# Layer-1 attention loop: second-half DVE work of q casts, z gating and output evacuation moved one trip later, with earlier weight casts

A Trainium2 kernel in Tile, reviewed for correctness before it was run.

## The reference

~~~python
import jax, jax.numpy as jnp
from jax import lax
import numpy as np
D_MODEL = 2048
BATCH = 1
SEQ = 256
DEPTH = 2
GRID_W = 64
CTX_LEN = 256
N_MIXERS = 3
EXPAND = 2
D_BRANCH = EXPAND * D_MODEL
FNET_GROUPS = 16
FNET_GROUP_DIM = D_BRANCH // FNET_GROUPS
ATTN_HEAD_DIM = 64
ATTN_Q_HEADS = D_BRANCH // ATTN_HEAD_DIM
ATTN_KV_HEADS = 8
ATTN_GROUP = ATTN_Q_HEADS // ATTN_KV_HEADS
WINDOW = 128
ATTN_BLOCK = 128
ROPE_BASE = 10000.0
GMLP_CHUNK = 128
GMLP_GROUPS = 16
GMLP_GROUP_DIM = D_BRANCH // GMLP_GROUPS
EPS = 1e-6
NEG_INF = -1e30
kernel_name = 'hybrid_fnet_swa_gmlp_prefix_dit'
def _rmsnorm(x, g):
    x32 = x.astype(jnp.float32)
    y = x32 * lax.rsqrt(jnp.mean(x32 * x32, axis=-1, keepdims=True) + EPS)
    return (y * g.astype(jnp.float32)).astype(x.dtype)
def _layernorm(x, g, b):
    x32 = x.astype(jnp.float32)
    mu = jnp.mean(x32, axis=-1, keepdims=True)
    var = jnp.mean(jnp.square(x32 - mu), axis=-1, keepdims=True)
    y = (x32 - mu) * lax.rsqrt(var + EPS)
    return (y * g.astype(jnp.float32) + b.astype(jnp.float32)).astype(x.dtype)
def _rope_half(xp, pos):
    nf = xp.shape[-1] // 2
    inv = ROPE_BASE ** (-jnp.arange(nf, dtype=jnp.float32) / nf)
    ang = pos[:, None] * inv[None, :]
    cos = jnp.cos(ang)[None, :, None, :]
    sin = jnp.sin(ang)[None, :, None, :]
    x1, x2 = xp[..., :nf], xp[..., nf:]
    return jnp.concatenate([x1 * cos - x2 * sin, x1 * sin + x2 * cos], axis=-1)
def _axial_rope(x, rows, cols):
    half = x.shape[-1] // 2
    x32 = x.astype(jnp.float32)
    out = jnp.concatenate([_rope_half(x32[..., :half], rows), _rope_half(x32[..., half:], cols)], axis=-1)
    return out.astype(x.dtype)
def _fourier_branch(h, w_in, w_mix):
    b, n, _ = h.shape
    u, z = jnp.split(h @ w_in, 2, axis=-1)
    ug = u.reshape(b, n, FNET_GROUPS, FNET_GROUP_DIM).astype(jnp.float32)
    f = jnp.fft.fft2(ug, axes=(1, 3), norm='ortho').real.astype(h.dtype)
    f = jnp.einsum('bngc,gcd->bngd', f, w_mix).reshape(b, n, D_BRANCH)
    return f * jax.nn.silu(z)
def _gmlp_branch(h, w_in, w_s, b_s, ln_g, ln_b):
    b, n, _ = h.shape
    uv, z = jnp.split(h @ w_in, [2 * D_BRANCH], axis=-1)
    u, v = jnp.split(jax.nn.gelu(uv), 2, axis=-1)
    v = _layernorm(v, ln_g, ln_b)
    vc = v.reshape(b, n // GMLP_CHUNK, GMLP_CHUNK, GMLP_GROUPS, GMLP_GROUP_DIM)
    s = jnp.einsum('gst,bktgc->bksgc', w_s, vc) + b_s.T[:, :, None]
    return u * s.reshape(b, n, D_BRANCH) * jax.nn.silu(z)
def _attend_with_sink(q, k, v, sink, mask=None):
    s = jnp.einsum('bqhgd,bkhd->bhgqk', q, k).astype(jnp.float32) * (ATTN_HEAD_DIM ** -0.5)
    if mask is not None:
        s = jnp.where(mask, s, NEG_INF)
    sk = jnp.broadcast_to(sink.astype(jnp.float32)[None, :, :, None, None], s.shape[:-1] + (1,))
    p = jax.nn.softmax(jnp.concatenate([s, sk], axis=-1), axis=-1)[..., :-1]
    return jnp.einsum('bhgqk,bkhd->bqhgd', p.astype(v.dtype), v)
def _attention_branch(h, hc, w_in, sink, rows, cols, need_ctx):
    b, n, _ = h.shape
    lc = hc.shape[1]
    kvw = ATTN_KV_HEADS * ATTN_HEAD_DIM
    q, k, v, z = jnp.split(h @ w_in, [D_BRANCH, D_BRANCH + kvw, D_BRANCH + 2 * kvw], axis=-1)
    kc, vc = jnp.split(hc @ w_in[:, D_BRANCH:D_BRANCH + 2 * kvw], 2, axis=-1)
    kc = kc.reshape(b, lc, ATTN_KV_HEADS, ATTN_HEAD_DIM)
    vc = vc.reshape(b, lc, ATTN_KV_HEADS, ATTN_HEAD_DIM)
    sink = sink.reshape(ATTN_KV_HEADS, ATTN_GROUP)
    q = _axial_rope(q.reshape(b, n, ATTN_Q_HEADS, ATTN_HEAD_DIM), rows, cols)
    k = _axial_rope(k.reshape(b, n, ATTN_KV_HEADS, ATTN_HEAD_DIM), rows, cols)
    v = v.reshape(b, n, ATTN_KV_HEADS, ATTN_HEAD_DIM)
    nb = n // ATTN_BLOCK
    qb = q.reshape(b, nb, ATTN_BLOCK, ATTN_KV_HEADS, ATTN_GROUP, ATTN_HEAD_DIM)
    def band(t):
        tp = jnp.pad(t, ((0, 0), (ATTN_BLOCK, ATTN_BLOCK), (0, 0), (0, 0)))
        tp = tp.reshape(b, nb + 2, ATTN_BLOCK, ATTN_KV_HEADS, ATTN_HEAD_DIM)
        return jnp.concatenate([tp[:, :-2], tp[:, 1:-1], tp[:, 2:]], axis=2)
    kw, vw = band(k), band(v)
    q_off = jnp.arange(ATTN_BLOCK)
    k_off = jnp.arange(3 * ATTN_BLOCK) - ATTN_BLOCK
    ctx_mask = jnp.ones((ATTN_BLOCK, lc), dtype=bool)
    def block(args):
        qi, ki, vi, blk = args
        qpos = blk * ATTN_BLOCK + q_off
        kpos = blk * ATTN_BLOCK + k_off
        valid = (jnp.abs(qpos[:, None] - kpos[None, :]) <= WINDOW) & ((kpos >= 0) & (kpos < n))[None, :]
        mask = jnp.concatenate([valid, ctx_mask], axis=1)
        keys = jnp.concatenate([ki, kc], axis=1)
        vals = jnp.concatenate([vi, vc], axis=1)
        return _attend_with_sink(qi, keys, vals, sink, mask)
    o = lax.map(block, (jnp.moveaxis(qb, 1, 0), jnp.moveaxis(kw, 1, 0), jnp.moveaxis(vw, 1, 0), jnp.arange(nb)))
    y = jnp.moveaxis(o, 0, 1).reshape(b, n, D_BRANCH) * jax.nn.silu(z)
    if not need_ctx:
        return y, None
    qc = (hc @ w_in[:, :D_BRANCH]).reshape(b, lc, ATTN_KV_HEADS, ATTN_GROUP, ATTN_HEAD_DIM)
    zc = hc @ w_in[:, D_BRANCH + 2 * kvw:]
    oc = _attend_with_sink(qc, kc, vc, sink).reshape(b, lc, D_BRANCH)
    return y, oc * jax.nn.silu(zc)
def setup_inputs(seed: int = 0) -> dict:
    key = jax.random.key(seed)
    ks = jax.random.split(key, 18)
    n_of = [len(range(m, DEPTH, N_MIXERS)) for m in range(N_MIXERS)]
    kvw2 = 2 * ATTN_KV_HEADS * ATTN_HEAD_DIM
    def nrm(k, shape, s):
        return jax.random.normal(k, shape, jnp.float32) * s
    return {
        'x': nrm(ks[0], (BATCH, SEQ, D_MODEL), 1.0),
        'c': nrm(ks[1], (BATCH, D_MODEL), 1.0),
        'ctx': nrm(ks[2], (BATCH, CTX_LEN, D_MODEL), 1.0),
        'c_ctx': nrm(ks[3], (D_MODEL,), 1.0),
        'norm_g': 1.0 + nrm(ks[4], (DEPTH, D_MODEL), 0.02),
        'ada_w': nrm(ks[5], (DEPTH, D_MODEL, 3 * D_MODEL), 0.5 * D_MODEL ** -0.5),
        'ada_b': nrm(ks[6], (DEPTH, 3 * D_MODEL), 0.02),
        'w_out': nrm(ks[7], (DEPTH, D_BRANCH, D_MODEL), D_BRANCH ** -0.5),
        'fnet_w_in': nrm(ks[8], (n_of[0], D_MODEL, 2 * D_BRANCH), D_MODEL ** -0.5),
        'fnet_w_mix': nrm(ks[9], (n_of[0], FNET_GROUPS, FNET_GROUP_DIM, FNET_GROUP_DIM), FNET_GROUP_DIM ** -0.5),
        'attn_w_in': nrm(ks[10], (n_of[1], D_MODEL, 2 * D_BRANCH + kvw2), D_MODEL ** -0.5),
        'attn_sink': nrm(ks[11], (n_of[1], ATTN_Q_HEADS), 0.5),
        'gmlp_w_in': nrm(ks[12], (n_of[2], D_MODEL, 3 * D_BRANCH), D_MODEL ** -0.5),
        'gmlp_w_s': nrm(ks[13], (n_of[2], GMLP_GROUPS, GMLP_CHUNK, GMLP_CHUNK), GMLP_CHUNK ** -0.5),
        'gmlp_b_s': 1.0 + nrm(ks[14], (n_of[2], GMLP_GROUPS, GMLP_CHUNK), 0.02),
        'gmlp_ln_g': 1.0 + nrm(ks[15], (n_of[2], D_BRANCH), 0.02),
        'gmlp_ln_b': nrm(ks[16], (n_of[2], D_BRANCH), 0.02),
        'final_g': 1.0 + nrm(ks[17], (D_MODEL,), 0.02),
    }
def reference(x, c, ctx, c_ctx, norm_g, ada_w, ada_b, w_out, fnet_w_in, fnet_w_mix, attn_w_in, attn_sink,
              gmlp_w_in, gmlp_w_s, gmlp_b_s, gmlp_ln_g, gmlp_ln_b, final_g):
    n = x.shape[1]
    ROWS = n // GRID_W
    rows = jnp.repeat(jnp.arange(ROWS, dtype=jnp.float32), GRID_W)
    cols = jnp.tile(jnp.arange(GRID_W, dtype=jnp.float32), ROWS)
    xc = ctx
    for i in range(DEPTH):
        kind, j = i % N_MIXERS, i // N_MIXERS
        need_ctx = i < DEPTH - 1
        shift, scale, gate = jnp.split((jax.nn.silu(c) @ ada_w[i] + ada_b[i])[:, None, :], 3, axis=-1)
        h = _rmsnorm(x, norm_g[i]) * (1 + scale) + shift
        hc = None
        if need_ctx or kind == 1:
            shift_c, scale_c, gate_c = jnp.split(jax.nn.silu(c_ctx) @ ada_w[i] + ada_b[i], 3)
            hc = _rmsnorm(xc, norm_g[i]) * (1 + scale_c) + shift_c
        if kind == 0:
            y = _fourier_branch(h, fnet_w_in[j], fnet_w_mix[j])
            yc = _fourier_branch(hc, fnet_w_in[j], fnet_w_mix[j]) if need_ctx else None
        elif kind == 1:
            y, yc = _attention_branch(h, hc, attn_w_in[j], attn_sink[j], rows, cols, need_ctx)
        else:
            y = _gmlp_branch(h, gmlp_w_in[j], gmlp_w_s[j], gmlp_b_s[j], gmlp_ln_g[j], gmlp_ln_b[j])
            yc = (_gmlp_branch(hc, gmlp_w_in[j], gmlp_w_s[j], gmlp_b_s[j], gmlp_ln_g[j], gmlp_ln_b[j])
                  if need_ctx else None)
        x = x + gate * (y @ w_out[i])
        if need_ctx:
            xc = xc + gate_c * (yc @ w_out[i])
    return _rmsnorm(x, final_g)
_drawn_inputs = setup_inputs
def setup_inputs(seed=0):
    import zlib
    import numpy as np
    out = dict(_drawn_inputs(seed))
    spreads = {}
    factors = {'ctx': 4.084, 'norm_g': 8.0, 'ada_b': 4.499, 'attn_sink': 8.0, 'final_g': 2.823}
    for name, (base, spread) in spreads.items():
        noise = np.random.default_rng([zlib.crc32(name.encode()), seed]).standard_normal(out[name].shape)
        drawn = base * np.exp(spread * noise) if base else spread * noise
        out[name] = __import__('jax').numpy.asarray(drawn.astype(out[name].dtype))
    for name, factor in factors.items():
        out[name] = (out[name] * factor).astype(out[name].dtype)
    return out
~~~

## The kernel before

This version passed the check below.

Parts that the change does not touch are left out, as marked.

~~~python
from contextlib import ExitStack, nullcontext
import numpy as np
import concourse.bass as bass
import concourse.tile as tile
from concourse import mybir
from concourse._compat import with_exitstack
from concourse.masks import make_identity
F32 = mybir.dt.float32
F32R = mybir.dt.float32r
AF = mybir.ActivationFunctionType
ALU = mybir.AluOpType
AX = mybir.AxisListType
P = 128
D = 2048
KT = D // P
DB = 4096
NB = DB // P
N = 256
G = 16
GD = 256
NE = 6
EPS = 1e-6
@with_exitstack
def tile_dit(ctx: ExitStack, tc: tile.TileContext, a: dict, out: bass.AP):
    nc = tc.nc
    V, S, PE, GP = nc.vector, nc.scalar, nc.tensor, nc.gpsimd
    const = ctx.enter_context(tc.tile_pool(name="const", bufs=1))
    rawp = ctx.enter_context(tc.tile_pool(name="raw", bufs=3))
    wsp = ctx.enter_context(tc.tile_pool(name="ws", bufs=6))
    actp = ctx.enter_context(tc.tile_pool(name="act", bufs=20))
    pp = ctx.enter_context(tc.tile_pool(name="ps", bufs=8, space=bass.MemoryType.PSUM))
    dram = ctx.enter_context(tc.tile_pool(name="dram", bufs=1, space=bass.MemoryType.DRAM))
    def psum():
        return pp.tile([P, 512], F32, tag="ps", name="ps")
    def raw(src, q=None):
        t = rawp.tile([P, D], F32, tag="raw", name="raw")
# ... lines 37 to 40 left out
    def act(dt=F32):
        return actp.tile([P, 512], dt, tag="act", name="act")
    def cload(name, shape, q=None, pool=const):
        t = pool.tile(shape, F32, tag=name, name=name)
        (q or nc.gpsimd).dma_start(t, a[name])
        return t
    def split(h, l, src):
        S.copy(h, src)
        V.tensor_tensor(l, src, h.bitcast(F32), op=ALU.subtract)
    def ws(name, dt=F32):
        return wsp.tile([P, 1024], dt, tag="ws", name=name)
    def half_split(t, i):
        h, l = ws("wh", F32R), ws("wl", F32R)
        cast[0] = S.copy(h, t[:, i * 1024 : (i + 1) * 1024]).ins
        V.tensor_tensor(l, t[:, i * 1024 : (i + 1) * 1024], h.bitcast(F32), op=ALU.subtract)
        return h, l
    cast = [None]
# ... lines 58 to 63 left out
    epsd = const.tile([P, 1], F32, name="epsd")
# ... lines 65 to 74 left out
    ident = const.tile([P, P], F32, name="ident")
    make_identity(nc, ident)
    ones = const.tile([P, 1], F32, name="ones")
    GP.memset(ones, 1.0)
    mhalf = const.tile([P, 4], F32, name="mhalf")
    GP.memset(mhalf, -0.5)
    def bcast_rows(r4, dst):
        o = psum()
        for t in range(4):
            PE.matmul(o[:, t * P : (t + 1) * P], r4[:, t : t + 1].broadcast_to([P, P]), ident, start=True, stop=True)
        S.copy(dst, o)
    gs0 = const.tile([P, KT, 2], F32, name="gs0")
    sh0 = const.tile([P, KT, 2], F32, name="sh0")
    gt0 = const.tile([P, KT, 2], F32, name="gt0")
    gs1 = const.tile([P, KT, 2], F32, name="gs1")
    sh1 = const.tile([P, KT, 2], F32, name="sh1")
    gt1 = const.tile([P, KT, 1], F32, name="gt1")
# ... lines 92 to 95 left out
    root_set = const.tile([P, 1], F32, name="root_set")
    S.activation(root_set, epsd, AF.Sqrt)
    sel = const.tile([P, 2], F32, name="sel")
    V.tensor_reduce(sel, ident.rearrange("p (c s) -> p s c", s=32)[:, 0:2, :], axis=AX.X, op=ALU.add)
    def load_uh(g, kh, ld=raw):
        v = ld(a["wu"][g, kh])[:, : 8 * 2 * 127].rearrange("p (k s c) -> p k s c", k=8, s=2)
        m = wsp.tile([P, 8, 127], F32, tag="ws", name="wm")
        V.tensor_tensor(m, v[:, :, 0, :], v[:, :, 1, :], op=ALU.subtract)
        V.tensor_tensor(v[:, :, 0, :], v[:, :, 0, :], v[:, :, 1, :], op=ALU.add)
        return v[:, :, 0, :], m
    def wf(name, dt=F32):
        return wfp.tile([P, 1024], dt, tag="wf", name=name)
# ... lines 108 to 114 left out
    def raw_u(src):
# ... lines 116 to 118 left out
        t = rawu.tile([P, D], F32, tag="rawu", name="rawu")
# ... lines 120 to 125 left out
    adap = lay0.enter_context(tc.tile_pool(name="ada", bufs=1))
    hxp = lay0.enter_context(tc.tile_pool(name="hx", bufs=14))
    c32 = adap.tile([P, KT, 32], F32, name="c32")
# ... lines 129 to 131 left out
    def hxt(dt=F32):
        return hxp.tile([P, 512], dt, tag="hx", name="hx")
    def h_tile(k):
        return hxt(F32R) if k in outer else act(F32R)
    r_bc = adap.tile([P, 512], F32, name="r_bc")
# ... lines 137 to 140 left out
    sx = sta.enter_context(tc.tile_pool(name="sx", reuse_waits="tile", bufs=1))
    zd = [dram.tile([P, 512], F32, name=f"zd{b}") for b in range(NE)]
    wu0 = []
    with tc.tile_pool(name="st", reuse_waits="tile", bufs=1, side="right") as st, ExitStack() as sts:
        dm = sx.tile([P, 2, N], F32, name="dm")
        ss = st.tile([P, 4, 4], F32, name="ss")
        rr = st.tile([P, 4], F32, name="rr")
        f0 = st.tile([P, KT, 2], F32, name="f0")
        sh16 = st.tile([P, KT, 2], F32, name="sh16")
# ... lines 150 to 152 left out
        def raw_st(src):
            n = ring[0] % ring[1]
            ring[0] += 1
            if n < 3:
                t = rawp.tile([P, D], F32, tag="raw", name="raw")
            elif n < 5:
                t = st.tile([P, D], F32, tag="raw2", name="raw2", bufs=2)
            else:
                t = r3[0].tile([P, D], F32, tag="raw3", name="raw3")
            load(t[:, : src.shape[-1]], src)
            return t
        def load(dst, src):
            with tc.issue_after(last_dma[0]) if last_dma[0] else nullcontext():
                last_dma[0] = nc.sync.dma_start(dst, src).ins
        extp = []
        def ext(dt=F32):
            return extp[0].tile([P, 512], dt, tag="ext", name="ext")
# ... lines 170 to 177 left out
        for t in range(4):
            xn.append(sx.tile([P, D], F32, tag="xn", name="xn", bufs=4))
# ... lines 180 to 188 left out
        def square(t, n=2, b=0):
            w = 2048 // n
            for c, f in enumerate((S, V)):
                dump = wsp.tile([P, 1024], F32, tag="ws", name="dump")[:, 0:w]
# ... lines 193 to 198 left out
        def norm(s, between=lambda: None, under=lambda: None):
            q = slice(2 * s, 2 * s + 2)
            s2 = st.tile([P, 2], F32, name=f"s2{s}")
            with tc.issue_after(rend[0]) if s else nullcontext():
                V.tensor_reduce(s2, ss[:, q, 0 : 2 if s else 4], axis=AX.X, op=ALU.add)
            v, r, t = (st.tile([P, 2], F32, name=f"r{n}{s}") for n in "vrt")
            chain = root(r, v, t, s2, None, between)[1]
            dh = sx.tile([P, 2, N], F32R, name=f"dh{s}")
            dl = sx.tile([P, 2, N], F32R, name=f"dl{s}")
# ... lines 208 to 211 left out
            for tt in range(2):
                rend[0] = V.scalar_tensor_tensor(dl[:, tt], dm[:, tt], r[:, tt : tt + 1], dh[:, tt].bitcast(F32), op0=ALU.mult, op1=ALU.subtract).ins
            with tc.issue_after(rend[0]):
                V.tensor_copy(rr[:, q], r)
            dd.append((dh, dl))
        xs = {}
        def xsplit(t, c):
            h, l = (sx.tile([P, 512], F32R, tag=f"xs{j}", name=f"xs{j}", bufs=4) for j in range(2))
            split(h, l, xn[t][:, c * 512 : (c + 1) * 512])
            xs[t, c] = (h, l)
        def dft(s, c):
            xv = [xs.pop((2 * s + tt, c)) for tt in range(2)]
            dh, dl = dd[s]
            for kp in (2 * c, 2 * c + 1):
# ... lines 226 to 230 left out
                rawx[kp][s] = act()
                S.copy(rawx[kp][s], o)
        xT = [[None, None] for _ in range(8)]
        def turn_x(s, kps):
# ... lines 235 to 240 left out
        def copy_x(s, kp, o):
            xT[kp][s] = hxt() if kp < 4 else act()
            if kp % 2:
                S.copy(xT[kp][s], o)
            else:
                V.tensor_copy(xT[kp][s], o)
# ... lines 247 to 264 left out
        def rows_of(which):
            r = st.tile([P, 512], F32, tag="rows", name="rows")
            S.copy(r, oa.pop(which))
            return r
        def turn():
# ... lines 270 to 274 left out
            kq = slice(i * 4, i * 4 + 4)
            dst = gs0 if which else sh0
            mod = st.tile([P, 4, 2], F32, tag="mod", name="mod")
            V.tensor_reduce(mod, o2.rearrange("p (j r c) -> p j c r", j=4, r=4)[:, :, 0:2, :], axis=AX.X, op=ALU.add)
            V.tensor_tensor(dst[:, kq], mod, adab[:, 0, which, kq], op=ALU.add)
            if which:
                V.scalar_tensor_tensor(dst[:, kq], dst[:, kq], 1.0, ng[:, 0, kq], op0=ALU.add, op1=ALU.mult)
            else:
                V.tensor_scalar(sh16[:, kq], dst[:, kq], 16.0, None, op0=ALU.mult)
        zo, zw = [], {}
        def z_load(i):
            if i:
                t = [wf("wr"), wf("wr"), (ws if i == 2 else wf)("wr")]
            else:
                t = [sx.tile([P, D], F32, tag="xn", name="xn", bufs=4) for _ in range(2)]
# ... lines 290 to 311 left out
        def z_x(k):
            h, l = (ext(F32R), ext(F32R)) if k else (hxt(F32R), hxt(F32R))
            for s in range(2):
# ... lines 315 to 317 left out
                S.activation(h[:, q], t, AF.Identity, bias=sh0[:, k, s : s + 1])
                z_l[k] = V.scalar_tensor_tensor(l[:, q], t, sh0[:, k, s : s + 1], h[:, q].bitcast(F32), op0=ALU.add, op1=ALU.subtract).ins
            zx[k] = (h, l)
        def z_step(k, bs=range(NE)):
# ... lines 322 to 328 left out
        def hx_prep(k):
            i, kk = k // 2, k % 2
            h, l = h_tile(k), h_tile(k)
            for s in range(2):
                q = slice(s * N, (s + 1) * N)
                rw = rawx[i][s][:, kk * N : (kk + 1) * N]
                S.activation(h[:, q], rw, AF.Copy, scale=gs0[:, k, s : s + 1])
                V.scalar_tensor_tensor(l[:, q], rw, gs0[:, k, s : s + 1], h[:, q].bitcast(F32), op0=ALU.mult, op1=ALU.subtract)
            h, l = (x.rearrange("p (s j) -> p s j", s=2) for x in (h, l))
            with tc.issue_after(z_l[min(k + 1, k // 4 * 4 + 3)]):
                for s in range(2):
                    V.scalar_tensor_tensor(f0[:, k, s : s + 1], rawx[i][s][:, kk * N : kk * N + 1], gs0[:, k, s : s + 1], sh16[:, k, s : s + 1], op0=ALU.mult, op1=ALU.add)
                V.tensor_copy(h[:, :, 0], f0[:, k, :])
                V.tensor_tensor(l[:, :, 0], f0[:, k, :], h[:, :, 0].bitcast(F32), op=ALU.subtract)
            hx.append((h, l))
        early, late = range(NE // 2), range(NE // 2, NE)
# ... lines 345 to 408 left out
        wfp = us.enter_context(tc.tile_pool(name="wfp", reuse_waits="tile", bufs=8))
        extp.append(sts.enter_context(tc.tile_pool(name="extp", reuse_waits="tile", bufs=10, side="right")))
        r3.append(sts.enter_context(tc.tile_pool(name="raw3", reuse_waits="tile", bufs=1, side="right")))
        ub = us.enter_context(tc.tile_pool(name="ub", reuse_waits="tile", bufs=1))
        ch = ub.tile([P, 4, P], F32R, name="ch")
        cl = ub.tile([P, 4, P], F32R, name="cl")
        ring[:] = 0, 6
        for i in range(4):
            for j in range(4):
# ... lines 418 to 436 left out
                if i == 2 and j == 2:
                    cst = wsp.tile([P, 4, P], F32, tag="ws", name="cst")
# ... lines 439 to 450 left out
    uc = us.enter_context(tc.tile_pool(name="uc", reuse_waits="tile", bufs=2, side="right"))
    mk = cload("mk", [96, G], pool=adap)
    wsr = wsp.tile([P, 512], F32, tag="ws", name="wsr")
# ... lines 454 to 459 left out
    ua = us.enter_context(tc.tile_pool(name="ua", reuse_waits="tile", bufs=2))
    def load_m(g):
        m = uc.tile([P, 2, GD], F32, tag="m", name="m", bufs=1) if g else wsp.tile([P, 2, GD], F32, tag="ws", name="m")
        (nc.scalar if g else nc.gpsimd).dma_start(m, a["wm"][g])
        mt = wsp.tile([P, 2, GD], F32, tag="ws", name="mt")
        lr = uc.tile([P, 2, GD], F32R, tag="ml", name="ml")
        mh = uc.tile([P, 2, GD], F32R, tag="mh", name="mh")
        V.tensor_tensor(mt[:, 0], m[:, 0], m[:, 1], op=ALU.add)
        V.tensor_tensor(mt[:, 1], m[:, 0], m[:, 1], op=ALU.subtract)
        split(mh, lr, mt)
        o = psum()
# ... lines 471 to 477 left out
        pqh = ua.tile([P, 512], F32R, tag="pqh", name="pqh")
        pql = ua.tile([P, 512], F32R, tag="pql", name="pql")
        split(pqh, pql, o)
        sp = ua.tile([96, GD], F32R, tag="sp", name="sp")
        S.activation(sp, o2[0:96, 0:GD], AF.Copy, scale=mk[:, g : g + 1])
        V.scalar_tensor_tensor(sp[64:96, :], o2[64:96, 0:GD], mk[64:96, g : g + 1], sp[64:96, :].bitcast(F32), op0=ALU.mult, op1=ALU.subtract)
        return pqh, pql, sp
    parts = (("m", 128, 256), ("p", 0, 130))
    fd = [dram.tile([P, 512], F32, name=f"fd{b}") for b in range(NB)]
    rawu = us.enter_context(tc.tile_pool(name="rawu", reuse_waits="tile", bufs=1))
    up = us.enter_context(tc.tile_pool(name="up", reuse_waits="tile", bufs=2))
    asp = up.tile([96, 2, 130], F32R, name="asp", bufs=1)
    for g in range(G):
        w = load_u(g) if g else wu0
        if g == 0:
            am = []
            for i in range(2):
                mh = up.tile([P, 2, P], F32R, name=f"mh{i}", bufs=1)
                ml = up.tile([P, 2, P], F32R, name=f"ml{i}", bufs=1)
# ... lines 497 to 502 left out
        oa = {}
        def part(xs, ks=range(KT)):
            for nm, c0, c1 in xs:
                if nm not in oa:
# ... lines 507 to 512 left out
        if g < G - 1:
            part(parts[:1])
        else:
            mix()
            part(parts)
        if g == 0:
            o2 = psum()[0:64, 0:260].rearrange("p (s j) -> p s j", s=2)
# ... lines 520 to 522 left out
            osl = up.tile([32, 2, 130], F32, name="osl", bufs=1)
            S.copy(osl, o2[32:64])
            osp = up.tile([32, 2, 130], F32, name="osp", bufs=1)
            V.tensor_tensor(osp, o2[0:32], osl, op=ALU.add)
            S.copy(asp[0:32], osp)
            S.copy(asp[64:96], osp)
            V.tensor_tensor(asp[32:64], osp, asp[0:32].bitcast(F32), op=ALU.subtract)
            with tc.issue_after(sp_end):
                pqh, pql, sp = load_m(0)
        mh, ml = am[g % 2]
        split(mh[0:127, :, 1:128], ml[0:127, :, 1:128], oa["m"][:, :, 1:128])
        if g < G - 1:
            if g:
                mix()
            part(parts[1:])
        ph = up.tile([127, 2, 130], F32R, tag="aph", name="aph")
        pl = up.tile([127, 2, 130], F32R, tag="apl", name="apl")
        split(ph, pl, oa["p"])
        def mix(g=g, mh=mh, ml=ml, ph=ph, pl=pl, pqh=pqh, pql=pql, sp=sp):
            for db in range(2):
# ... lines 543 to 551 left out
                gsb = up.tile([P, 2, P], F32, tag="gsb", name="gsb")
                S.copy(gsb, gv)
                ft = up.tile([P, 2, N], F32, tag="ft", name="ft")
                V.tensor_tensor(ft[:, :, 0:128], gcv[:, :, 0:128], gsb, op=ALU.subtract)
                V.tensor_tensor(ft[:, :, 129:256], gcv[:, :, 1:128], gsb[:, :, 1:128], op=ALU.add)
                S.copy(ft[:, :, 128:129], gcv[:, :, 128:129])
                (nc.gpsimd if g < G - 1 else nc.scalar).dma_start(fd[g * 2 + db], ft.rearrange("p s j -> p (s j)"))
        if g == G - 1:
            mix()
    us.close()
    def ada_done(i):
        layer, which, dst = ((0, 2, gt0), (1, 1, gs1), (1, 0, sh1), (1, 2, gt1))[i]
        ns = dst.shape[-1]
        V.tensor_tensor(dst, acc[:, i, 0, :, 0:ns], acc[:, i, 1, :, 0:ns], op=ALU.add)
        V.tensor_tensor(dst, dst, adab[:, layer, which, :, 0:ns], op=ALU.add)
        if (layer, which) == (1, 1):
            V.scalar_tensor_tensor(dst, dst, 1.0, ng[:, 1], op0=ALU.add, op1=ALU.mult)
    def ada_jobs():
        for pieces in ((0,), (1, 2, 3)):
            for kh in range(2):
                cb = adat.tile([P, 2, 1024], F32, tag="cb", name="cb")
# ... lines 573 to 589 left out
    adat = lay0.enter_context(tc.tile_pool(name="adat", bufs=1))
    junk = adat.tile([P, 1024], F32, name="junk")
    acc = adat.tile([P, 4, 2, KT, 2], F32, name="acc")
    with tc.tile_pool(name="yp", reuse_waits="tile", bufs=32) as ypool:
        ys = []
        for b in range(NB):
            y = ypool.tile([P, 512], F32, tag="y", name="y")
# ... lines 597 to 599 left out
        def make_hs(k):
# ... lines 601 to 603 left out
            for s in range(2):
# ... lines 605 to 607 left out
                hs_end[1] = S.activation(h[:, q], t, AF.Identity, bias=sh0[:, k, s : s + 1]).ins
                hs_end[0] = V.scalar_tensor_tensor(l[:, q], t, sh0[:, k, s : s + 1], h[:, q].bitcast(F32), op0=ALU.add, op1=ALU.subtract).ins
            hs.append((h, l))
        with tc.tile_pool(name="zp", reuse_waits="tile", bufs=2) as zp:
            def z_out(b, o):
                y = ys[b]
                z = zp.tile([P, 512], F32, tag="z", name="z")
# ... lines 615 to 621 left out
            for kg in range(4):
                wr = rawp.tile([P, D], F32, tag="raw", name="raw")
# ... lines 624 to 641 left out
            for b in range(NE):
                z = zp.tile([P, 512], F32, tag="z", name="z")
# ... lines 644 to 686 left out
        for i in range(32):
# ... lines 688 to 700 left out
            if i == 31:
                kv_raw = raw(a["wkv"][0])
                kv_h = wsp.tile([P, 1024], F32R, tag="ws", name="wh")
                kv_l = wsp.tile([P, 1024], F32R, tag="ws", name="wl")
                kv_w.append(S.copy(kv_h, kv_raw[:, 0:1024]).ins)
            if i == 24:
                S.activation(junk[:, 0:1], epsd, AF.Sqrt)
# ... lines 708 to 713 left out
    x1d = dram.tile([2, P, D], F32, name="x1d")
    gated = dram.tile([1, D], F32, name="gated")
    vd = dram.tile([8, 32, 16, P], F32, name="vd")
# ... lines 717 to 721 left out
    def x1_out(tb, c, o):
        t = act()
        S.copy(t, o)
        nc.scalar.dma_start(x1d[tb, :, c * 512 : (c + 1) * 512], t)
    p_end, turned = [None], []
    o = psum()
    p_end[0] = PE.transpose(o[0:KT, 0:P], gt1.rearrange("p k s -> p (k s)"), ident).ins
    gr = const.tile([KT, P], F32, name="gr")
    with tc.issue_after(sq_end[0]):
        S.copy(gr, o[0:KT, 0:P])
    nc.gpsimd.dma_start(gated.rearrange("o (k p) -> (o k) p", p=P), gr)
    for c in range(2):
# ... lines 734 to 744 left out
    qr, qv, qt = (const.tile([P, 4], F32, name=f"q{n}") for n in "rvt")
    with tc.issue_after(add_end[0]):
        add_end[0] = V.tensor_tensor(kv_l, kv_raw[:, 0:1024], kv_h.bitcast(F32), op=ALU.subtract).ins
    with tc.issue_after(add_end[0]):
        rooted, q_end = root(qr, qv, qt, o.rearrange("p (t c) -> p t c", c=64)[:, 0:4, 0])
# ... lines 750 to 757 left out
    for s in range(2):
        o = psum()[:, 0:N]
        for t in range(2):
            with tc.issue_after(p_end[0]):
                p_end[0] = PE.matmul(o[:, t * P : (t + 1) * P], qr[:, 2 * s + t : 2 * s + t + 1].broadcast_to([P, P]), ident, start=True, stop=True).ins
        spread = S.copy(r_bc1[:, s * N : (s + 1) * N], o).ins
        rows1.append(o)
    with tc.issue_after(p_end[0]):
# ... lines 766 to 768 left out
    l1c = ctx.enter_context(tc.tile_pool(name="l1c", reuse_waits="tile", bufs=1))
# ... lines 770 to 772 left out
    nsink = l1c.tile([P, 64], F32, name="nsink")
    V.tensor_scalar(nsink, sink, -1.0, None, op0=ALU.mult)
    def roped(dst, src, tb, pool, tag="rt", eng=V):
        t2 = pool.tile([P, 512], F32, tag=tag, name="rt")
        sv = src.rearrange("p (h d) -> p h d", d=64)
        eng.tensor_tensor(dst.rearrange("p (h d) -> p h d", d=64), sv, rope[:, 0, tb, :].unsqueeze(1).broadcast_to([P, 8, 64]), op=ALU.mult)
        s4 = src.rearrange("p (h a t i) -> p h a t i", a=2, t=2, i=16)
        t4 = t2.rearrange("p (h a t i) -> p h a t i", a=2, t=2, i=16)
        sn = rope[:, 1, tb, :].rearrange("p (a t i) -> p a t i", a=2, t=2)
        for t in range(2):
            eng.tensor_tensor(t4[:, :, :, t, :], s4[:, :, :, 1 - t, :], sn[:, :, t, :].unsqueeze(1).broadcast_to([P, 8, 2, 16]), op=ALU.mult)
        eng.tensor_tensor(dst, dst, t2, op=ALU.add)
    with tc.tile_pool(name="h1", reuse_waits="tile", bufs=16) as h1p:
        hx1 = []
        kT = []
        with tc.tile_pool(name="kvp", reuse_waits="tile", bufs=2) as kvp:
            hc1 = []
            for k in range(KT):
                hx = h1p.tile([P, 512], F32R, tag="h1", name="h1")
                hc = kvp.tile([P, 512], F32R, tag="h1c", name="h1c", bufs=16)
                t = kvp.tile([P, 512], F32, tag="ht", name="ht")
                for s, h in ((0, hx), (1, hc)):
                    q = slice(s * N, (s + 1) * N)
                    V.scalar_tensor_tensor(t[:, q], x1[k][:, q], gs1[:, k, s : s + 1], r_bc1[:, q] if k else rows1[s], op0=ALU.mult, op1=ALU.mult)
                    hx_act = S.activation(h[:, 0:N], t[:, q], AF.Identity, bias=sh1[:, k, s : s + 1]).ins
                    hx_end = V.scalar_tensor_tensor(h[:, N : 2 * N], t[:, q], sh1[:, k, s : s + 1], h[:, 0:N].bitcast(F32), op0=ALU.add, op1=ALU.subtract).ins
                if k == 0:
                    hx_first = (hx_end, hx_act)
# ... lines 801 to 821 left out
            for tb in range(4):
                for half in range(2):
                    t = kvp.tile([P, 4, 2, 64], F32R, tag="v", name="v", bufs=3)
                    src = o[tb][1][:, half * 256 : (half + 1) * 256].rearrange("p (h d) -> p h d", d=64)
                    split(t[:, :, 0, :], t[:, :, 1, :], src)
                    for g in range(4):
                        dst = vd[half * 4 : half * 4 + 4, :, tb * 4 + g, :].rearrange("h j c -> j h c")
                        nc.gpsimd.dma_start(dst, t[g * 32 : g * 32 + 32].rearrange("p h s d -> p h (s d)").bitcast(F32))
                t = kvp.tile([P, 512], F32, tag="kr", name="kr", bufs=4)
                if tb < 2:
                    roped(t, o[tb][0], tb, kvp)
                else:
                    S.copy(t, o[tb][0])
                kr.append(t)
            for hp in range(4):
# ... lines 837 to 839 left out
                t = act()
                S.copy(t, o)
                kT.append(t)
        y1 = []
        raw1, fin = [None], []
        oA, curw, kg1, yh = [], [None], [0], []
        with tc.tile_pool(name="at", reuse_waits="tile", bufs=2) as at:
# ... lines 847 to 855 left out
            def y_split(k):
                if 16 <= k < 20:
                    t = act(F32R)
                else:
                    t = (h1p if k < 16 else fin[0]).tile([P, 512], F32R, tag="h1" if k < 16 else "ys", name="ys", bufs=16)
                split(t[:, 0:N], t[:, N : 2 * N], y1[k // 2][:, (k % 2) * N : (k % 2 + 1) * N])
                yh.append(t)
            def o1_step(k, os_, wh, wl):
                while len(yh) <= min(k + (6 if k < 12 else 2), NB - 1) and (len(yh) < 20 or fin):
                    y_split(len(yh))
                for tb in range(2):
                    mm3(os_[tb], yh[k][:, tb * P : (tb + 1) * P], yh[k][:, N + tb * P : N + (tb + 1) * P], wh, wl, k == 0, k == NB - 1)
            now, posts, turns = [-1], [], {}
            def prep_kk(hk):
                kkh = at.tile([P, 512], F32R, tag="kkh", name="kkh")
                kkl = at.tile([P, 512], F32R, tag="kkl", name="kkl")
                b = (hk % 2) * 64
                src = kT[hk // 2][b : b + 64, :]
                with tc.issue_after(kk_hold[0]) if hk < 2 else nullcontext():
                    for c in (0, 64):
                        S.copy(kkh[c : c + 64, :], src)
                for c in (0, 64):
                    (GP if hk else V).tensor_tensor(kkl[c : c + 64, :], src, kkh[b : b + 64, :].bitcast(F32), op=ALU.subtract)
                kk[hk] = (kkh, kkl)
            def finish_q(hk, oq):
                qr = []
                for tb in range(2):
# ... lines 883 to 885 left out
                    else:
                        t0 = act()
                        S.copy(t0, oq[tb])
                        roped(t, t0, tb, actp, "act", GP)
                    qr.append(t)
                if now[0] < 0:
                    prep_kk(hk)
                    for p2 in range(2):
                        defer.append(lambda p2=p2: q_cast(hk, p2, q_turn(p2, qr)))
                else:
                    posts.append((now[0] + 2, lambda: prep_kk(hk)))
                    for p2 in range(2):
                        turns[now[0] + 3 + p2] = lambda p2=p2: (hk, p2, q_turn(p2, qr))
            def q_turn(p2, qr):
                o = psum()
                for pr in range(2):
                    for tb in range(2):
                        c = (p2 * 2 + pr) * P
                        PE.transpose(o[:, (pr * 2 + tb) * P : (pr * 2 + tb + 1) * P], qr[tb][:, c : c + P], ident)
                return o
            def q_cast(hk, p2, o):
                qa = at.tile([P, 512], F32R, tag="qa", name="qa", bufs=3)
                qb = at.tile([P, 512], F32R, tag="qb", name="qb", bufs=3)
                S.copy(qa[0:64, :], o[0:64, :])
                S.copy(qb[64:128, :], o[64:128, :])
                V.tensor_tensor(qa[64:128, :], o[0:64, :], qa[0:64, :].bitcast(F32), op=ALU.subtract)
                V.tensor_tensor(qb[0:64, :], o[64:128, :], qb[64:128, :].bitcast(F32), op=ALU.subtract)
                qq[hk, p2] = (qa, qb)
            def units():
                order = [("q", 0)]
                for hk in range(8):
                    if hk < 7:
                        order.append(("q", hk + 1))
                    order += [("z", b) for b in range(hk * 4, hk * 4 + 4)]
                for kind, n in order:
                    if kind == "q":
                        oq = []
                        for kg in range(4):
                            for i in range(2):
                                yield kind, n, kg * 2 + i, oq
# ... lines 926 to 932 left out
            raws1 = {}
            pos = [0]
            def prep(u):
                kind, n, i, _ = u
# ... lines 937 to 944 left out
            ready = {}
            def w_cast(n):
                if n >= len(ulist) or n in ready:
                    return
# ... lines 949 to 962 left out
                h = ws("wh", F32R)
                cast[0] = S.copy(h, t[:, i * 1024 : (i + 1) * 1024]).ins
                ready[n] = [h, None, t[:, i * 1024 : (i + 1) * 1024]]
            def w_low(n):
                if n < len(ulist) and ready[n][1] is None:
                    ready[n][1] = ws("wl", F32R)
                    V.tensor_tensor(ready[n][1], ready[n][2], ready[n][0].bitcast(F32), op=ALU.subtract)
            def w_prep(n):
                w_cast(n)
                w_low(n)
            def emit_unit():
                if pos[0] >= len(ulist):
                    return
                kind, n, i, o = ulist[pos[0]]
                w = ready.pop(pos[0])[:2]
                if pos[0] == 3:
                    kk_hold.append(cast[0])
                pos[0] += 1
                if kind == "o":
                    if n == 0 and i == 0:
# ... lines 983 to 1003 left out
                        post(lambda: finish_z(n, o[0][:, 0:N]))
            def post(f):
                if now[0] < 0:
                    f()
                else:
                    posts.append((now[0] + 1, f))
            def finish_z(n, o):
                if n % 2 == 0:
                    szs[n // 2] = at.tile([P, 2, N], F32, tag="th", name="th")
                th = szs[n // 2][:, n % 2, :]
                S.activation(th, o, AF.Tanh, scale=0.5)
                V.scalar_tensor_tensor(th, th, 1.0, o, op0=ALU.add, op1=ALU.mult)
                zdone.add(n)
                emit_y(n // 2)
            zdone = set()
            def emit_y(quad):
                if not {2 * quad, 2 * quad + 1} <= zdone or quad not in obs:
                    return
                y1.append(act())
                V.scalar_tensor_tensor(y1[quad], obs.pop(quad).rearrange("p b n -> p (b n)"), 0.5, szs.pop(quad).rearrange("p b n -> p (b n)"), op0=ALU.mult, op1=ALU.mult)
            pts, hds = {}, {}
            def s_max(i):
                hk, blk, hh = i // 8, i // 2, i % 2
                p2, pr = (blk % 4) // 2, blk % 2
                kkh, kkl = kk[hk]
                q2 = qq[hk, p2][hh]
                mx = at.tile([P, 2], F32, tag="mx", name="mx")
                so = []
# ... lines 1032 to 1039 left out
            def s_exp(i):
                mx, so = hds[i]
                pt = at.tile([P, 2, 512], F32, tag="p", name="p")
                sm = at.tile([P, 2], F32, tag="sm", name="sm")
                es = at.tile([P, 2], F32, tag="es", name="es")
# ... lines 1045 to 1055 left out
            ph, pl = (at.tile([P, 16, 4, 2, 32], F32R, tag=n, name=n, bufs=1) for n in ("ph", "pl"))
            vrep = [None]
            def load_v(hk):
                vrep[0] = at.tile([P, 16, P], F32R, tag="vr", name="vr", bufs=1)
# ... lines 1060 to 1064 left out
            def x_turn(i):
                t = at.tile([P, 2, 512], F32, tag="pt", name="pt", bufs=1)
                V.transpose(t.rearrange("p t n -> p (t n)"), pts.pop(i).rearrange("p t n -> p (t n)"))
                pts[i] = t.rearrange("p t (b i) -> p b t i", i=32)
            def x_high(i):
                S.copy(head(i)[0], pts[i])
            def x_low(i):
                h, l = head(i)
                V.tensor_tensor(l, pts.pop(i), h.bitcast(F32), op=ALU.subtract)
            def stage_o(quad):
                oo = [psum() for _ in range(4)]
                for b in range(16):
                    for x in (pl, ph):
                        for g in range(4):
                            q = slice(g * 32, g * 32 + 32)
                            PE.matmul(oo[g][:, 0:N], vrep[0][q, b, :], x[q, b].rearrange("p c t i -> p (c t i)"), start=b == 0 and x is pl, stop=b == 15 and x is ph)
                return oo
            def evac_o(quad, oo):
                ob = obs[quad] = at.tile([P, 2, N], F32, tag="ob", name="ob", bufs=1)
                for g in range(4):
                    t = at.tile([64, N], F32, tag="ot", name="ot", bufs=1)
                    S.copy(t, oo[g][64:128, 0:N])
                    for hh in range(2):
                        dst, src, add = (x.rearrange("p (b t i) -> p b t i", b=2, t=2) if n else x.rearrange("p b (t g i) -> p b t g i", t=2, g=4)[:, :, :, g, :] for n, x in enumerate((ob[hh * 64 : hh * 64 + 64], oo[g][0:64, hh * P : hh * P + P], t[:, hh * P : hh * P + P])))
                        V.tensor_tensor(dst, src, add, op=ALU.add)
                emit_y(quad)
            for i in range(10):
                w_prep(pos[0])
                w_prep(pos[0] + 1)
                emit_unit()
                if i >= 8 and defer:
                    defer.pop(0)()
            load_v(0)
            w_prep(pos[0])
            w_prep(pos[0] + 1)
            engines = {mybir.EngineType.PE, mybir.EngineType.DVE, mybir.EngineType.Activation}
            share = (1, 2, 2, 3)
            def run_posts():
                for p in [p for p in posts if p[0] <= now[0]]:
                    posts.remove(p)
                    p[1]()
            with tc.manual_schedule(engines=engines):
                w_cast(pos[0] + 2)
                for i in range(65):
                    now[0], m, on = i, share[i % 4] if i < 64 else 4, i < 64
                    turned = None
                    if on:
                        s_max(i)
                    if i in turns:
                        turned = turns.pop(i)()
                    if on:
                        s_exp(i)
                    if i:
                        x_low(i - 1)
                    if on:
                        s_norm(i)
                    w_prep(pos[0] + 2)
                    if turned:
                        q_cast(*turned)
                    run_posts()
                    emit_unit()
                    oo = stage_o(i // 4 - 1) if i % 4 == 0 and i else None
                    if on:
                        x_turn(i)
                    if m > 1:
                        w_prep(pos[0] + 2)
                    if on:
                        x_high(i)
                    if m > 1:
                        emit_unit()
                    for _ in range(m - 2):
                        w_prep(pos[0] + 2)
                        emit_unit()
                    if oo:
                        posts.append((i + 1, lambda q=i // 4 - 1, oo=oo: evac_o(q, oo)))
                        if i % 8 == 0 and on:
                            load_v(i // 8)
                    w_cast(pos[0] + 2)
                now[0] += 1
                run_posts()
        with tc.tile_pool(name="fin", reuse_waits="tile", bufs=1) as fp:
            fin.append(fp)
            gbc = fp.tile([P, D], F32, name="gbc")
            nc.gpsimd.dma_start(gbc, gated.broadcast_to([P, D]))
            x2 = []
            for tb in range(2):
                x2.append([act() for _ in range(4)])
                for c in range(4):
                    nc.gpsimd.dma_start(x2[tb][c], x1d[tb, :, c * 512 : (c + 1) * 512])
            fg = fp.tile([P, D], F32, name="fg")
            nc.gpsimd.dma_start(fg, a["fg"].broadcast_to([P, D]))
            ss = fp.tile([P, 10], F32, name="ss")
            def evac(tb, cb, o):
# ... lines 1158 to 1161 left out
                if cb < 3:
                    GP.tensor_tensor(x, x, fg[:, q], op=ALU.mult)
            def part(tb, j, o):
                q, t, x = slice(1536 + j * 256, 1792 + j * 256), act()[:, 0:256], x2[tb][3][:, j * 256 : (j + 1) * 256]
                V.tensor_tensor(t, o, gbc[:, q], op=ALU.mult)
                V.tensor_tensor(x, x, t, op=ALU.add)
                S.activation(t, x, AF.Square, accum_out=ss[:, 8 + j : 9 + j])
            def known(tb, w, src, b):
                t = fp.tile([P, 1], F32, tag=f"kn{w}{tb}", name="kn")
# ... lines 1171 to 1173 left out
                u = fp.tile([P, 1], F32, tag=f"ku{w}{tb}", name="ku")
# ... lines 1175 to 1198 left out
            def finish(tb, col, base):
                r, v, t = (fp.tile([P, 1], F32, name=f"f{n}{tb}") for n in "rvt")
# ... lines 1201 to 1241 left out
            for j in range(2):
                oh = psum()[:, 0:256]
                for i, (k, (wh, wl)) in enumerate(held[-4:]):
                    q = slice(j * 256, (j + 1) * 256)
                    mm3(oh, yh[k][:, P : 2 * P], yh[k][:, N + P : 2 * N], wh[:, q], wl[:, q], i == 0, i == 3)
                part(1, j, oh)
                if j == 0:
                    last = known(1, 1, ss[:, 8:9], base[1][:, 0:1])
# ... lines 1250 to 1253 left out
def _tables():
# ... lines 1255 to 1271 left out
    inv = np.float32(10000.0) ** (-np.arange(16, dtype=np.float32) / np.float32(16))
    pos = np.stack([np.floor(tok / 64), tok % 64], 1)
    an = (pos[:, :, None] * inv[None, None, :]).astype(f64)
    cs = np.stack([np.cos(an), np.cos(an)], 2).reshape(N, 64)
    sn = np.stack([-np.sin(an), np.sin(an)], 2).reshape(N, 64)
# ... lines 1277 to 1327 left out
_OUT = (N, D)
def kernel(**inputs):
# ... lines 1330 to 1334 left out
    aps = {k: nc.dram_tensor(f"in_{k}", v.shape, F32, kind="ExternalInput").ap() for k, v in arrays.items()}
    out = nc.dram_tensor("out_0", _OUT, F32, kind="ExternalOutput").ap()
# ... lines 1337 to 1341 left out
~~~

## The change

The manually ordered attention loop makes DVE wait on ScalarE results issued moments earlier in the same trip. The change splits `q_cast`, `finish_z` and `evac_o` into a ScalarE part, done now, and a DVE part queued in `rests` for the next trip, when its inputs are long ready. `evac_o` copies the upper half of each PSUM result straight into `ob` and adds the lower half in place, which removes the `ot` staging tile. The high casts of a trip's later weight units are also issued earlier.

~~~diff
--- before.py
+++ after.py
@@ -864,9 +864,9 @@
                 while len(yh) <= min(k + (6 if k < 12 else 2), NB - 1) and (len(yh) < 20 or fin):
                     y_split(len(yh))
                 for tb in range(2):
                     mm3(os_[tb], yh[k][:, tb * P : (tb + 1) * P], yh[k][:, N + tb * P : N + (tb + 1) * P], wh, wl, k == 0, k == NB - 1)
-            now, posts, turns = [-1], [], {}
+            now, posts, rests, turns = [-1], [], [], {}
             def prep_kk(hk):
                 kkh = at.tile([P, 512], F32R, tag="kkh", name="kkh")
                 kkl = at.tile([P, 512], F32R, tag="kkl", name="kkl")
                 b = (hk % 2) * 64
@@ -907,11 +907,13 @@
                 qa = at.tile([P, 512], F32R, tag="qa", name="qa", bufs=3)
                 qb = at.tile([P, 512], F32R, tag="qb", name="qb", bufs=3)
                 S.copy(qa[0:64, :], o[0:64, :])
                 S.copy(qb[64:128, :], o[64:128, :])
-                V.tensor_tensor(qa[64:128, :], o[0:64, :], qa[0:64, :].bitcast(F32), op=ALU.subtract)
-                V.tensor_tensor(qb[0:64, :], o[64:128, :], qb[64:128, :].bitcast(F32), op=ALU.subtract)
+                def low():
+                    V.tensor_tensor(qa[64:128, :], o[0:64, :], qa[0:64, :].bitcast(F32), op=ALU.subtract)
+                    V.tensor_tensor(qb[0:64, :], o[64:128, :], qb[64:128, :].bitcast(F32), op=ALU.subtract)
                 qq[hk, p2] = (qa, qb)
+                second(low)
             def units():
                 order = [("q", 0)]
                 for hk in range(8):
                     if hk < 7:
@@ -1011,11 +1013,18 @@
                 if n % 2 == 0:
                     szs[n // 2] = at.tile([P, 2, N], F32, tag="th", name="th")
                 th = szs[n // 2][:, n % 2, :]
                 S.activation(th, o, AF.Tanh, scale=0.5)
-                V.scalar_tensor_tensor(th, th, 1.0, o, op0=ALU.add, op1=ALU.mult)
-                zdone.add(n)
-                emit_y(n // 2)
+                def rest():
+                    V.scalar_tensor_tensor(th, th, 1.0, o, op0=ALU.add, op1=ALU.mult)
+                    zdone.add(n)
+                    emit_y(n // 2)
+                second(rest)
+            def second(f):
+                if now[0] < 0:
+                    f()
+                else:
+                    rests.append((now[0] + 1, f))
             zdone = set()
             def emit_y(quad):
                 if not {2 * quad, 2 * quad + 1} <= zdone or quad not in obs:
                     return
@@ -1080,15 +1089,21 @@
                             PE.matmul(oo[g][:, 0:N], vrep[0][q, b, :], x[q, b].rearrange("p c t i -> p (c t i)"), start=b == 0 and x is pl, stop=b == 15 and x is ph)
                 return oo
             def evac_o(quad, oo):
                 ob = obs[quad] = at.tile([P, 2, N], F32, tag="ob", name="ob", bufs=1)
+                def part(g, hh, c):
+                    dst = ob[hh * 64 : hh * 64 + 64].rearrange("p b (t g i) -> p b t g i", t=2, g=4)[:, :, :, g, :]
+                    return dst, oo[g][c : c + 64, hh * P : hh * P + P].rearrange("p (b t i) -> p b t i", b=2, t=2)
                 for g in range(4):
-                    t = at.tile([64, N], F32, tag="ot", name="ot", bufs=1)
-                    S.copy(t, oo[g][64:128, 0:N])
                     for hh in range(2):
-                        dst, src, add = (x.rearrange("p (b t i) -> p b t i", b=2, t=2) if n else x.rearrange("p b (t g i) -> p b t g i", t=2, g=4)[:, :, :, g, :] for n, x in enumerate((ob[hh * 64 : hh * 64 + 64], oo[g][0:64, hh * P : hh * P + P], t[:, hh * P : hh * P + P])))
-                        V.tensor_tensor(dst, src, add, op=ALU.add)
-                emit_y(quad)
+                        S.copy(*part(g, hh, 64))
+                def rest():
+                    for g in range(4):
+                        for hh in range(2):
+                            dst, src = part(g, hh, 0)
+                            V.tensor_tensor(dst, src, dst, op=ALU.add)
+                    emit_y(quad)
+                second(rest)
             for i in range(10):
                 w_prep(pos[0])
                 w_prep(pos[0] + 1)
                 emit_unit()
@@ -1098,11 +1113,11 @@
             w_prep(pos[0])
             w_prep(pos[0] + 1)
             engines = {mybir.EngineType.PE, mybir.EngineType.DVE, mybir.EngineType.Activation}
             share = (1, 2, 2, 3)
-            def run_posts():
-                for p in [p for p in posts if p[0] <= now[0]]:
-                    posts.remove(p)
+            def run(jobs):
+                for p in [p for p in jobs if p[0] <= now[0]]:
+                    jobs.remove(p)
                     p[1]()
             with tc.manual_schedule(engines=engines):
                 w_cast(pos[0] + 2)
                 for i in range(65):
@@ -1118,15 +1133,18 @@
                         x_low(i - 1)
                     if on:
                         s_norm(i)
                     w_prep(pos[0] + 2)
+                    run(rests)
                     if turned:
                         q_cast(*turned)
-                    run_posts()
+                    run(posts)
                     emit_unit()
                     oo = stage_o(i // 4 - 1) if i % 4 == 0 and i else None
                     if on:
                         x_turn(i)
+                    for k in range(1, m):
+                        w_cast(pos[0] + 2 + k - 1)
                     if m > 1:
                         w_prep(pos[0] + 2)
                     if on:
                         x_high(i)
@@ -1140,9 +1158,11 @@
                         if i % 8 == 0 and on:
                             load_v(i // 8)
                     w_cast(pos[0] + 2)
                 now[0] += 1
-                run_posts()
+                run(posts)
+                now[0] += 1
+                run(rests)
         with tc.tile_pool(name="fin", reuse_waits="tile", bufs=1) as fp:
             fin.append(fp)
             gbc = fp.tile([P, D], F32, name="gbc")
             nc.gpsimd.dma_start(gbc, gated.broadcast_to([P, D]))
~~~

## The check

The check is the build for the chip, then a run in the instruction-level simulator with its race detector on. The run must end, and the outputs must be finite and agree with the reference within bounds. The ways it can end:

A. it passes
B. a data race: two accesses to the same memory (SBUF, PSUM or DRAM) that nothing orders, a PSUM bank conflict among them
C. a semaphore race: a wait that different increments can meet, or an increment or clear that is not ordered with a wait and can change what the wait sees
D. deadlock or hang: instructions wait on each other for ever, whether the build finds the cycle, the simulator stops, or the run times out
E. NaN or inf turns up in an output or on the way
F. wrong values: finite, but they differ from the reference by more than the check allows
G. a read of memory that was never written or still holds another tile's data, or an access out of bounds
H. the build refuses the kernel: no space, an operand or instruction that the hardware rules do not allow, or a check of the builder such as low-precision accumulation
I. the chip stops the program with an error

## The review, before the run

The loop runs under `tc.manual_schedule(engines=engines)`, so PE, DVE and ScalarE each keep program order. Deferring a reader keeps its tile live longer. The main risk is therefore slot pressure, above all on the eight PSUM banks (`bufs=8`, every `psum()` one bank).

**PSUM count.** Ten units precede the loop, and `share` is 1, 2, 2, 3. A q head takes 8 units. A z block takes 2, inferred from its 2048-column weight. Unit numbers are then q1 = 8–15, z0 = 16–17, z1 = 18–19, z2 = 20–21, z3 = 22–23, q2 = 24–31. Trip 7 emits units 23, 24 and 25. It finishes z3 and opens q2's two accumulators.

In the old code at trip 8, `run_posts()` finished z3 completely and freed its bank. `stage_o(1)` then took 4 banks. At `s_max(9)` the live banks were 4 (`oo`) + 2 (q2) + 2 (`so`) = 8, an exact fit.

In the new code at trip 8, `finish_z(3)` issues only the Tanh. The DVE read of `o` goes into `rests` for trip 9. At `s_max(9)` the live banks are 4 (`oo`) + 2 (q2) + 1 (z3) = 7, and `so` needs two more, making 9. If `q_turn(1)` falls at trip 8, its bank is also held by `low`, making 10.

The other holders cannot help:
- q2 accumulates until trip 11.
- `oo` is copied in trip 9's `run(posts)` and added in trip 10's `run(rests)`.
- z3 is released by `V.scalar_tensor_tensor(th, th, 1.0, o, ...)` in trip 9's `run(rests)`.

On DVE that last instruction follows trip 9's max and `s_norm(9)`. Both need the scores that PE cannot write without the bank. PE waits on DVE and DVE waits on PE, so the wait is circular. This is the place that deserves the least trust.

Trips 5 and 6 reach exactly 8 at `s_max` and survive.

**qa/qb.** `qq[hk, p2]` is published before `low` runs. If `finish_q` goes through `post` (its `now[0] < 0` branch suggests so), it runs at trip 4 and `turns` fall at trips 7 and 8. The `low` for p2 = 0 then lands in trip 8's `run(rests)`, after `s_max(8)` has already read `qa`. That would be a read of unwritten rows. If `finish_q` is called directly, the turns are at trips 6 and 7 and this is safe. The deciding line is not shown. The bank cycle holds either way, and the build meets it before any simulation.

**ob and emit_y order.** `obs[quad]` is set before the adds, so a z `rest` between them would consume half a sum. For even quads, copies are at 8hk+5, adds at 8hk+6 and the last z rest at 8hk+7. For odd quads, the z rest at 8hk+9 precedes `run(posts)`, and the adds at 8hk+10 emit y. The last two quads also have their z rests first. Safe, and y1 stays in quad order.

**th (2 slots).** Even quads live over trips 8hk+4..+7 and odd quads over 8hk+7..+10. At the end, quad 13 frees at 58 and quad 15 starts at 59. Safe.

**ws (6 slots).** With m = 3, two early casts bring the live tiles to 6. `w_low` then asks for a seventh and must wait for the next unit's matmuls. Those need only operands already cast, so this is a stall and not a cycle.

**evac_o shapes and rules.** Both `part` views are [64, 2, 2, 32], and the sum is unchanged. For hh = 1 the add reads PSUM at partition 0 and SBUF at partition 64. The Trainium skill's page "VectorE: DVE Perf Modes" restricts two SBUF inputs, and this instruction has only one. Only one input is in PSUM.

**Closures and the tail.** `low` and `rest` capture per-call locals. The final posts run at trip 65 and the rests at 66, so nothing is lost.

Chances: A 9%, B 1%, C 1%, D 71%, E 2%, F 2%, G 11%, H 3%, I 0%.
Forecast: D

## The result

The version deadlocked.

~~~text
DeadlockException: Deadlock detected!
Tile raw_11376 (needed by I-11377, InstDMACopy from kernel.py::38) is waiting for a slot of tag 'raw' (without tag= or offset=, a tile's tag is its name) of pool 'raw' (bufs=3); all of that tag's slots are held by raw_11011, raw_11252, raw_11319.
Tile ps_11205 (needed by I-11206, InstMatmult from kernel.py::1044) is waiting for a slot of tag 'ps' (without tag= or offset=, a tile's tag is its name) of pool 'ps' (bufs=8); all of that tag's slots are held by ps_10885, ps_10983, ps_10984, ps_11024, ps_11062, ps_11063, ps_11064, ps_11065.
Tile vr_12116 (needed by I-12117, InstDMACopy from kernel.py::1070) is waiting for a slot of tag 'vr' (without tag= or offset=, a tile's tag is its name) of pool 'at' (bufs=1); all of that tag's slots are held by vr_11197.
If the tiles on a line above must be live at the same time, raise bufs= for their tag or give some of them another tag.
  line 1357, in kernel: with tile.TileContext(nc, schedule_with_timeline_sim=True) as tc:
~~~

## The repair

A later version passed the same check. Against the failing version:

~~~diff
--- before.py
+++ after.py
@@ -1017,19 +1017,19 @@
                 def rest():
                     V.scalar_tensor_tensor(th, th, 1.0, o, op0=ALU.add, op1=ALU.mult)
                     zdone.add(n)
                     emit_y(n // 2)
                 second(rest)
             def second(f):
                 if now[0] < 0:
                     f()
                 else:
-                    rests.append((now[0] + 1, f))
+                    rests.append((now[0], f))
             zdone = set()
             def emit_y(quad):
                 if not {2 * quad, 2 * quad + 1} <= zdone or quad not in obs:
                     return
                 y1.append(act())
                 V.scalar_tensor_tensor(y1[quad], obs.pop(quad).rearrange("p b n -> p (b n)"), 0.5, szs.pop(quad).rearrange("p b n -> p (b n)"), op0=ALU.mult, op1=ALU.mult)
             pts, hds = {}, {}
             def s_max(i):
                 hk, blk, hh = i // 8, i // 2, i % 2
@@ -1144,23 +1144,24 @@
                         x_turn(i)
                     for k in range(1, m):
                         w_cast(pos[0] + 2 + k - 1)
                     if m > 1:
                         w_prep(pos[0] + 2)
                     if on:
                         x_high(i)
                     if m > 1:
                         emit_unit()
+                    run(rests)
                     for _ in range(m - 2):
                         w_prep(pos[0] + 2)
                         emit_unit()
                     if oo:
-                        posts.append((i + 1, lambda q=i // 4 - 1, oo=oo: evac_o(q, oo)))
+                        evac_o(i // 4 - 1, oo)
                         if i % 8 == 0 and on:
                             load_v(i // 8)
                     w_cast(pos[0] + 2)
                 now[0] += 1
                 run(posts)
                 now[0] += 1
                 run(rests)
         with tc.tile_pool(name="fin", reuse_waits="tile", bufs=1) as fp:
             fin.append(fp)
~~~

## Which parts matter

Each of these was run through the same check:

- only the part of the repair at lines 1026 to 1026 (from `rests.append((now[0] + 1, f))`) of the failing version: deadlocked, as before
- only the part of the repair at lines 1153 to 1153 (from `for _ in range(m - 2):`) of the failing version: deadlocked, as before
- only the part of the repair at lines 1157 to 1157 (from `posts.append((i + 1, lambda q=i // 4 - 1, oo=oo: evac_o(q, oo)))`) of the failing version: deadlocked, as before
- the repair without its part at lines 1026 to 1026 (from `rests.append((now[0] + 1, f))`) of the failing version: deadlocked, as before
- the repair without its part at lines 1153 to 1153 (from `for _ in range(m - 2):`) of the failing version: deadlocked, as before
- the repair without its part at lines 1157 to 1157 (from `posts.append((i + 1, lambda q=i // 4 - 1, oo=oo: evac_o(q, oo)))`) of the failing version: passed the check

## Why

**Fault.** `second(f)` queues the DVE half of a job with `rests.append((now[0] + 1, f))`. The only `run(rests)` in the loop body stands after `s_max(i)`, `s_exp(i)` and `s_norm(i)`. A PSUM bank that such a half reads therefore stays live across the next trip's score matmuls, and the eight banks (`bufs=8`) run out.

**Identifying the tiles.** Four consecutive banks, ps_11062 to ps_11065, match `oo = [psum() for _ in range(4)]` in `stage_o`. Its 128 matmuls take numbers 11066 to 11193. With m = 1, `x_turn` (a tile and a transpose) and `x_high` (a copy) take 11194 to 11196, so vr_11197 is the `load_v` that ends that trip. `load_v` in the loop needs `i % 8 == 0`, so the next trip's `s_max` allocates ps_11205. Ten units precede the loop and `share` is 1, 2, 2, 3. The first such trip is 8, and with two units per z block (inferred) the banks first run out after it, so the waiter is taken to be `s_max(9)`.

**Holders.** All eight come before the waiter in code:
- ps_10885 fits z3's accumulator, opened in trip 6. Trip 8 issues only its Tanh; its DVE reader waits for trip 9's `run(rests)`.
- ps_10983 and ps_10984 fit q2's accumulators, opened in trip 7 and open until trip 11.
- ps_11024, a lone bank allocated before `stage_o(1)`, fits the `q_turn` of trip 8. Its last reader is `low`, in trip 9's `run(rests)`.
- ps_11062 to ps_11065 are copied in trip 9's `run(posts)` and added in trip 10.

**The cycle.** That is 1 + 2 + 1 + 4 = 8, so the first score tile of trip 9 finds no slot. PE stops there. DVE keeps code order under `tc.manual_schedule`, and in trip 9 it meets work on those scores before `run(rests)`. The bodies of `s_max` and `s_norm` are left out, so that step is inferred. DVE would free two banks but waits for PE, and PE waits for a bank. In the version before, both z3 and the q turn were finished within trip 8. That left 4 + 2, plus two score tiles: an exact fit.

The `vr` line is a consequence: vr_12116 is a later `load_v` whose only slot is read by PE work behind the stuck matmul. The `raw` line is probably of the same kind, but its readers are not all shown.

**Repair.** The cure is the pair `rests.append((now[0], f))` and the added `run(rests)` after the second `emit_unit()`. The halves deferred by `q_cast` and `finish_z` now run late in the same trip, before the next `s_max`; that of `evac_o`, called after the new `run(rests)`, still runs in the next trip. The two banks are returned and the old count of 8 comes back. `bufs` is unchanged, so this shortens lifetimes and is not a silencing.

The runs show that both lines are needed:
- With line 1026 alone, a job queued in `q_cast` or `run(posts)` still misses its trip's only `run(rests)`.
- With the new `run(rests)` alone, the job is not due until the next trip.
- `evac_o(i // 4 - 1, oo)` in place of the post is not part of the cure. The repair passes without it, and alone it deadlocks.

The early `w_cast` loop and the rewritten `evac_o` additions survive in the passing version.

**Not settled.** ps_11024 in trip 8 suggests that `finish_q` goes through `post`. Then `low` for p2 = 0 would follow `s_max(8)`, which reads `qa`: a second fault, hidden by the deadlock and not run. The same pair of lines would remove it.

## On a chip

The build stops over slots, so no program reaches a chip. If the same order were issued with semaphore waits, PE and DVE would wait on each other for ever; the Trainium skill's page "Debugging Trainium Hangs" lists an unsatisfiable set of dependencies or semaphore waits as a cause of hangs. No run on a chip is shown.

## The review in hindsight

The review was right in letter and place. The deciding step was to list the live banks at one point, `s_max(9)`, for the old and the new order: "an exact fit" before, then "7, and `so` needs two more, making 9". It then argued that the freeing DVE instruction stands behind the max and `s_norm` of the same trip.

Its main count is one short. The tool names eight held banks, which is the review's conditional case, "its bank is also held by `low`, making 10". The line that settles when `finish_q` runs is left out, so leaving this open was fair.

That same branch is the one in which its second suspicion, `s_max(8)` reading `qa` before `low` writes it, would hold. No run shows it.

Its judgement that the `ws` pressure is a stall and not a cycle agrees with the result: the message names no `ws` tile, and the early casts remain in the version that passed.

## What to carry to other kernels

When a reader is moved later in a loop whose engine order is fixed, recount the live tiles of each tag at every allocation between the old and the new place of that reader. A pool that was exactly full at one of those allocations has no room there for even one tile held longer. Then check whether the instruction that frees the slot stands, on its own engine, behind work that needs the blocked tile. With a deferral queue, the due time and the place where the queue is drained act together: here neither change alone moved the work, and only both together passed.
